# A change to a kernel

A Trainium2 kernel in raw Bass. Each change is traced through the code before it is run; then its result is given, and at the end why.

## The inputs

From the reference program:

~~~python
D_MODEL = 1024
BATCH = 1
SEQ = 512
DEPTH = 2
DEC_BATCH = 8
DEC_SEQ = 4
PAST_LEN = 4096
PAGE_SIZE = 128
D_FF = 2816
ML_HEADS = 4
ML_DK = 128
ML_DV = D_MODEL // ML_HEADS
GLA_HEADS = 4
GLA_DK = 128
GLA_DV = D_MODEL // GLA_HEADS
GLA_RANK = 16
GLA_TAU = 16.0
LRU_WIDTH = D_MODEL
LRU_BLOCKS = 8
LRU_BW = LRU_WIDTH // LRU_BLOCKS
LRU_C = 8.0
CONV_W = 4
CHUNK = 64
N_BRANCH = 3
EPS = 1e-6
ML_QK = ML_HEADS * ML_DK
GLA_QK = GLA_HEADS * GLA_DK
SPLITS = (ML_QK, ML_QK, D_MODEL, D_MODEL, 2 * ML_HEADS, GLA_QK, GLA_QK, D_MODEL, D_MODEL, GLA_RANK, LRU_WIDTH, LRU_WIDTH, N_BRANCH * D_MODEL)
D_IN = ML_QK * 2 + D_MODEL * 2 + 2 * ML_HEADS + GLA_QK * 2 + D_MODEL * 2 + GLA_RANK + LRU_WIDTH * 2 + N_BRANCH * D_MODEL
kernel_name = 'hybrid_mlstm_gla_rglru_macaron_step'
F32 = jnp.float32
~~~

The reference program's inputs, by name, type and shape:

~~~text
x_prompt: float32 [1, 512, 1024]
x_sample: float32 [8, 4, 1024]
state_mlstm_C: float32 [2, 8, 4, 256, 128]
state_mlstm_n: float32 [2, 8, 4, 128]
state_mlstm_m: float32 [2, 8, 4]
state_gla_S: float32 [2, 8, 4, 128, 256]
state_lru_h: float32 [2, 8, 1024]
state_lru_conv: float32 [2, 8, 3, 1024]
norm_ffn1: float32 [2, 1024]
w_ffn1_in: float32 [2, 1024, 5632]
w_ffn1_out: float32 [2, 2816, 1024]
norm_mix: float32 [2, 1024]
w_in: float32 [2, 1024, 11288]
b_ml_if: float32 [2, 8]
g_ml_norm: float32 [2, 1024]
w_gla_lr2: float32 [2, 16, 512]
b_gla_gate: float32 [2, 512]
g_gla_norm: float32 [2, 1024]
w_conv: float32 [2, 4, 1024]
b_conv: float32 [2, 1024]
w_lru_a: float32 [2, 8, 128, 128]
b_lru_a: float32 [2, 1024]
w_lru_i: float32 [2, 8, 128, 128]
b_lru_i: float32 [2, 1024]
lru_lambda: float32 [2, 1024]
w_out: float32 [2, 1024, 1024]
norm_ffn2: float32 [2, 1024]
w_ffn2_in: float32 [2, 1024, 5632]
w_ffn2_out: float32 [2, 2816, 1024]
norm_final: float32 [1024]
~~~

## The kernel

This version passes the check below. Parts that the changes do not touch are left out, as marked.

~~~python
from contextlib import ExitStack
import concourse.bass as bass
from concourse import mybir
F32 = mybir.dt.float32
F32R = mybir.dt.float32r
I32 = mybir.dt.int32
ALU = mybir.AluOpType
ACT = mybir.ActivationFunctionType
ds = bass.ds
P = 128
D = 1024
KT = D // P
DEPTH = 2
T = 512
SEQS, TS = 8, 4
NS = SEQS * TS
N = T + NS
HALF = N // 2
FF = 2816
HEADS = 4
DK = 128
DV = D // HEADS
C = 128
NC = T // C
EPS = 1e-6
NEG = -1e30
LEVELS = [64, 32, 16, 8, 4, 2, 1]
NL = len(LEVELS)
NLS = 2
FF_HALVES = [12, 10]
assert sum(FF_HALVES) * P == FF
W_SLOT = 2048
FFN_BLOCKS = sum(FF_HALVES) + 2 * KT
FFN_TILES = 2 * sum(FF_HALVES) + 2 * KT
HEAD_BLOCKS, HEAD_TILES = 4, 8
LRU_BLOCKS, LRU_TILES = 3, 6
MIX_BLOCKS = 2 * HEADS * HEAD_BLOCKS + KT // 2 * LRU_BLOCKS
GATE_TILES = 2
MIX_TILES = GATE_TILES + 2 * HEADS * HEAD_TILES + KT // 2 * LRU_TILES
OUT_BLOCKS, OUT_TILES = KT // 2, KT
BLK_MIX = FFN_BLOCKS
BLK_OUT = BLK_MIX + MIX_BLOCKS
BLK_FFN2 = BLK_OUT + OUT_BLOCKS
LAYER_BLOCKS = BLK_FFN2 + FFN_BLOCKS
TILE_MIX = FFN_TILES
TILE_OUT = TILE_MIX + MIX_TILES
TILE_FFN2 = TILE_OUT + OUT_TILES
LAYER_TILES = TILE_FFN2 + FFN_TILES
V_MIX, V_FFN2, V_NEXT, V_GML, V_GGLA = 0, 8, 16, 24, 32
V_CONV, V_BCONV, V_BA, V_BI, V_LAM, V_BGLA = 40, 72, 80, 88, 96, 104
V_COLS = 108
V_FIRST = DEPTH * V_COLS
V_ALL = V_FIRST + KT
GATE_W = KT * P
STORES = 2 + HEADS * 3 + HEADS * 2 + 4
def spread(ap, dim, n):
    shape = list(ap.shape)
    shape[dim] = n
    return ap.broadcast_to(shape)
class Chain:
    def __init__(self, eng, sem, ready):
        self.eng, self.sem, self.ready, self.n = eng, sem, ready, 0
        self.spare = eng.alloc_register(f"{sem.name}_spare")
        eng.reg_mov(self.spare, 1)
    def hold(self):
        self.eng.reg_alu(self.spare, self.spare, 1, ALU.max)
    def end(self):
        self.eng.wait_ge(self.ready, self.spare)
    def restart(self):
        self.hold()
        self.eng.sem_clear(self.sem)
        self.n = 0
    def link(self, ins):
        self.n += 1
        ins.then_inc(self.sem, 1)
        self.eng.wait_ge(self.sem, self.n)
CONST_LOADS = 9
def trunk(nc, x_T, w_up1, w_down1, w_mix, w_gates, w_o, w_up2, w_down2, vec, b_if, w_lr2, w_ra, w_ri, consts, level_masks,
          m0, c0, n0, s0, h0, conv0, o_y, o_pc, o_pm, o_ps, o_ph, o_pconv,
          o_sc, o_sn, o_sm, o_ss, o_sh, o_sconv, rows_dram):
    with ExitStack() as ctx:
        def sb(name, shape, dt=F32, where=ctx):
            return where.enter_context(nc.sbuf_tensor(name, shape, dt))
        def sem(name):
            return ctx.enter_context(nc.semaphore(name))
# ... lines 86 to 92 left out
        V = sb("vectors", [P, V_ALL])
        ones = sb("ones", [P, P])
        ident = sb("ident", [P, P])
        eps_t = sb("eps_t", [P, 1])
# ... lines 97 to 106 left out
        nc8 = sb("nc8", [P, DEPTH * KT])
        masks = sb("masks", [P, NL, P], I32)
        neg_p = sb("neg_p", [P, P])
        neg_s = sb("neg_s", [NS, NS])
        seqm = sb("seqm", [NS, SEQS])
        reset = sb("reset", [P, N])
        bif = sb("bif", [HEADS, DEPTH, 2])
        m0t = sb("m0t", [HEADS, DEPTH, SEQS])
        t8 = sb("t8", [P, SEQS])
        m_out = sb("m_out", [HEADS, 1 + SEQS])
        ff = ExitStack()
        hh = sb("hh", [P, FF_HALVES[0], N], F32R, ff)
        hl = sb("hl", [P, FF_HALVES[0], N], F32R, ff)
        gwh, gwl = (t[:, FF_HALVES[1]:FF_HALVES[0], :].rearrange("p t n -> p (t n)")[:, 0:GATE_W] for t in (hh, hl))
        gs = sb("gs", [P, N], where=ff)
        us = sb("us", [P, N], where=ff)
        sg = sb("sg", [P, N], where=ff)
        hp = sb("hp", [P, N], where=ff)
        ff.close()
        merged = sb("merged", [P, KT, N])
        heads = ExitStack()
        qT = sb("qT", [P, N], where=heads)
        kT = sb("kT", [P, N], where=heads)
        qs = sb("qs", [P, N], where=heads)
        val = sb("val", [P, NC + 1, DV + P], where=heads)
        seven = sb("seven", [P, NL, N], where=heads)
        wS = sb("wS", [P, N], where=heads)
        Kw = sb("Kw", [P, NC, P], where=heads)
        Kts = sb("Kts", [NS, P], where=heads)
        Kws = sb("Kws", [NS, SEQS, P], where=heads)
        Cst = sb("Cst", [P, NC, DV + P], where=heads)
        CS = sb("CS", [P, SEQS, DV], where=heads)
        nS = sb("nS", [P, 2, SEQS], where=heads)
        qn = sb("qn", [P, NS], where=heads)
        hsq = sb("hsq", [P, 2, N], where=heads)
        Hh = sb("Hh", [P, 2, N], where=heads)
        Gm = sb("Gm", [P, 2, N], where=heads)
        tg = sb("tg", [P, N], where=heads)
        cols = sb("cols", [P, 8], where=heads)
        lr2 = sb("lr2", [P, P], where=heads)
        heads.close()
        lru = ExitStack()
        mh = sb("mh", [P, KT, N], F32R, lru)
        ml = sb("ml", [P, KT, N], F32R, lru)
        lxp = sb("lxp", [P, 2, T + 3], where=lru)
        lxs = sb("lxs", [P, 2, SEQS, TS + 3], where=lru)
        xc = sb("xc", [P, 2, N], where=lru)
        ii = sb("ii", [P, 2, N], where=lru)
        tt = sb("tt", [P, 2, N], where=lru)
        hseq = sb("hseq", [P, 2, N], where=lru)
        lyg = sb("lyg", [P, 2, N], where=lru)
        wra = sb("wra", [P, KT // 2, P], where=lru)
        wri = sb("wri", [P, KT // 2, P], where=lru)
        h0t = sb("h0t", [P, KT, SEQS], where=lru)
        cv0 = sb("cv0", [P, KT, SEQS, 3], where=lru)
# ... lines 162 to 166 left out
        def psum(name, shape):
            return ctx.enter_context(nc.psum_tensor(name, shape, F32))
        pair = [psum("stream_a", [P, 2, 512]), psum("stream_b", [P, 2, 512])]
        Q = psum("mix", [P, 4, 512])
# ... lines 171 to 176 left out
        tile_free = sem("tile_free")
# ... lines 178 to 194 left out
        state_stored = sem("state_stored")
# ... lines 196 to 200 left out
        a_si, a_exin, a_ex = sem("a_si"), sem("a_exp_in"), sem("a_exp")
        a_scores, a_kw, a_u, a_c = sem("a_scores"), sem("a_weights"), sem("a_update"), sem("a_state")
        a_den, a_out, a_h, a_us = sem("a_denominator"), sem("a_out"), sem("a_h"), sem("a_sample_update")
        a_mean, a_hc, a_sq, a_sqs = sem("a_mean"), sem("a_centred"), sem("a_squares"), sem("a_square_sum")
# ... lines 205 to 218 left out
        RB, SI, EM, Ex = seven[:, 0:4, :], seven[:, 4, :], seven[:, 5, :], seven[:, 6, :]
# ... lines 220 to 222 left out
        def halves(ap):
            return ap.rearrange("p (a b) -> p a b", a=2)
        def banks(p):
            return p[:, :, 0:HALF]
        block = ctx.enter_context(nc.Block())
        @block.sync
        def _(sp):
            sp.dma_start(V[:], vec).then_inc(vec_loaded, 16)
            def load(n, slot, src):
                sp.wait_ge(split_done, n + 1)
                width = src.shape[1]
                sp.dma_start(stage[:, slot, 0:width], src).then_inc(block_loaded[slot], 16)
            def ffn(L, first, w_up, w_down, gates=False):
                n = L * LAYER_BLOCKS + first
                up = down = 0
# ... lines 238 to 266 left out
        def _(pool):
# ... lines 268 to 273 left out
            def split(half_n, through, slot, width):
                pool.wait_ge(block_loaded[slot], half_n * 16 + 16)
                pool.wait_ge(tile_done, through + 2)
                chain.hold()
                w = stage[:, slot, 0:width]
                chain.link(pool.tensor_tensor(wh[:, slot, 0:width], w, spread(zero_t[:], 1, width), ALU.add))
                pool.tensor_tensor(wl[:, slot, 0:width], stage[:, slot, 0:width],
                                   wh[:, slot, 0:width].bitcast(F32), ALU.subtract).then_inc(split_done, 1)
            def run(L, first, blocks, width, first_tile, tiles_each, ahead, before=None):
                half = L * (LAYER_BLOCKS // 2) + first // 2
                t = L * LAYER_TILES + first_tile
                last = t if before is None else L * LAYER_TILES + before
                chain.restart()
                split(half, last - ahead, 0, width)
                split(half, last, 1, width)
                with pool.Fori(1, blocks // 2) as i:
                    chain.restart()
                    for j in range(2):
                        split(half + i, t + (i * 2 + (j - 1)) * tiles_each, j, width)
            def gate_weights(L, free):
                pool.wait_ge(gate_loaded, L * 16 + 16)
                pool.wait_ge(tile_done, L * LAYER_TILES + (free + 2))
                chain.restart()
                chain.link(pool.tensor_tensor(gwh, gstage[:], spread(zero_t[:], 1, GATE_W), ALU.add))
                pool.tensor_tensor(gwl, gstage[:], gwh.bitcast(F32), ALU.subtract).then_inc(gate_split, 1)
            def ffn(L, first, first_tile, ahead, gates=False):
                for half, tiles in enumerate(FF_HALVES):
                    run(L, first, tiles, 2 * D, first_tile, 2, ahead)
                    if gates and half == 1:
                        gate_weights(L, first_tile)
                    run(L, first + tiles, KT, tiles * P, first_tile + 2 * tiles, 1, 2)
                    ahead = 1
                    first += tiles + KT
                    first_tile += 2 * tiles + KT
# ... lines 308 to 315 left out
        def _(pe):
            def three_pass(out, lhs, rhs, first, last):
                (lh, ll), (rh, rl) = lhs, rhs
                for a, b, f, z in ((lh, rh, first, False), (ll, rh, False, False), (lh, rl, False, last)):
                    mm = [pe.matmul(out(h), a(h), b(h), start=f, stop=z) for h in range(2)]
                return mm[-1]
            def block_ready(n):
                pe.wait_ge(split_done, n + 3)
# ... lines 324 to 341 left out
            def norm_squares():
                pe.wait_ge(const_loaded, 16 * CONST_LOADS)
                for h in range(2):
                    mm = pe.matmul(Q[:, h, 0:HALF], ones[:], acc[:, h * HALF:(h + 1) * HALF], start=True, stop=True)
                return mm
            def ffn_in_block(L, n, t, j, norm=None):
                block_ready(n)
                tile(t, 0, KT, 2 * P, 0, weights=(wh[:, j], wl[:, j]), fresh=norm)
                if norm is not None:
                    pe.wait_ge(acc_ready, norm)
                    norm_squares().then_inc(norm_sum, 1)
                tile(t + 1, 1, KT, 2 * P, P, weights=(wh[:, j], wl[:, j]))
            def ffn(L, first, first_tile, h_base, norm):
# ... lines 355 to 357 left out
                for half, tiles in enumerate(FF_HALVES):
# ... lines 359 to 367 left out
                    with pe.Fori(0, KT // 2) as i:
                        for j in range(2):
                            block_ready(i * 2 + (n + j))
                            tile(i * 2 + (t + j), j, tiles, P, 0, act=(hh, hl), weights=(wh[:, j], wl[:, j]),
                                 late=lambda left: pe.wait_ge(h_done, hd - left))
                    n, t = n + KT, t + KT
            def value_tiles(t, j):
                for which, starts in enumerate(([c * C for c in range(NC)], [N - C])):
                    pe.wait_ge(tile_free, t + which + 1)
                    for c, tok in enumerate(starts):
                        out = pair[which][:, c // 2, c % 2 * DV:(c % 2 + 1) * DV]
                        for k in range(KT):
                            for a, b, f, z in ((xh, wh, k == 0, False), (xl, wh, False, False),
                                               (xh, wl, False, k == KT - 1)):
                                mm = pe.matmul(out, a[:, k, tok:tok + C], b[:, j, k * DV:(k + 1) * DV],
                                               start=f, stop=z)
                    mm.then_inc(tile_done, 1)
            def pair_block(n, t, j, after_first=None):
                block_ready(n)
                tile(t, 0, KT, 2 * P, 0, weights=(wh[:, j], wl[:, j]))
                if after_first:
                    after_first()
                tile(t + 1, 1, KT, 2 * P, P, weights=(wh[:, j], wl[:, j]))
            def gate_block(L):
                pe.wait_ge(gate_split, L + 1)
                tile(L * LAYER_TILES + (TILE_MIX + 1), 1, KT, P, 0, weights=(gwh, gwl), count=GATE_TILES,
                     fresh=L * (3 * KT) + 2 * KT)
                pe.wait_ge(acc_ready, L * (3 * KT) + 2 * KT)
                norm_squares()
                for c in range(NC + 1):
                    tok = c * C if c < NC else N - C
                    mm = pe.matmul(Q[:, 2, c:c + 1], acc[:, tok:tok + C], ones[:, 0:1], start=True, stop=True)
                mm.then_inc(norm_sum, 1)
            def sample_states(b_, v, out_col, lhs_of):
                for s_ in range(SEQS):
                    mm = pe.matmul(Q[:, b_, out_col + s_ * TS:out_col + (s_ + 1) * TS], lhs_of(s_, v),
                                   qs[:, T + s_ * TS:T + (s_ + 1) * TS], start=False, stop=s_ == SEQS - 1,
                                   skip_group_check=True)
                return mm
            def sample_updates(pair_, b_, done):
                for e in range(2):
                    mm = pe.matmul(Q[:, b_, e * DV:(e + 1) * DV], Kws[:, 2 * pair_ + e, :], val[0:NS, NC, 0:DV],
                                   start=True, stop=True)
                mm.then_inc(done, 1)
            def column_sum(src, b_, done):
                for h in range(2):
                    mm = pe.matmul(Q[:, b_ + h, 0:HALF], ones[:], src[:, h * HALF:(h + 1) * HALF], start=True, stop=True)
                mm.then_inc(done, 1)
            def mlstm_head(L, i):
                B = L * HEADS + i
# ... lines 418 to 420 left out
                pair_block(n, t, 0)
                block_ready(n + 1)
                value_tiles(t + 2, 1)
                pe.wait_ge(tile_free, t + 4)
                pe.wait_ge(root_done, L * (2 * HEADS) + i + 1)
                pe.wait_ge(head_samples, taken)
                for c in range(NC):
                    sl = slice(c * C, (c + 1) * C)
                    pe.matmul(Q[:, 0, sl], kT[:, sl], qT[:, sl], start=True, stop=True)
                for c in range(NC):
                    sl = slice(c * C, (c + 1) * C)
                    pe.transpose(Q[:, 1, sl], kT[:, sl], ident[:])
                sm = slice(T, N)
                pe.matmul(Q[0:NS, 2, 0:NS], kT[:, sm], qT[:, sm], start=True, stop=True)
                pe.transpose(Q[0:NS, 2, NS:NS + P], kT[:, sm], ident[:])
                pe.wait_ge(a_rows, B * 16 + 16)
                for c in range(NC + 1):
                    m = C if c < NC else NS
                    mm = pe.matmul(Q[0:m, 2, 200 + c:201 + c], RB[0:1, 3, c * C:c * C + m], ones[0:1, 0:1],
                                   start=True, stop=True)
                mm.then_inc(a_scores, 1)
                def updates():
                    pe.wait_ge(a_kw, B + 1)
                    for c in range(NC):
                        pe.matmul(Q[:, c, 0:DV + P], Kw[:, c, :], val[:, c, :], start=True, stop=True).then_inc(a_u, 1)
                pair_block(n + 2, t + 4, 0, updates)
                def over_chunks(v):
                    vs = slice(v * P, (v + 1) * P)
                    for c in range(NC):
                        sl = slice(c * C, (c + 1) * C)
                        mm = pe.matmul(Q[:, v, sl], val[:, c, vs], wS[:, sl], start=True, stop=c == 0)
                        if c:
                            mm = pe.matmul(Q[:, v, sl], Cst[:, c - 1, vs], qs[:, sl], start=False, stop=True)
                    return mm
                pe.wait_ge(a_c, B * NC + NC)
                over_chunks(2)
                pe.wait_ge(a_cs, B * 32 + 32)
                for v in range(3):
                    pe.matmul(Q[:, 3, v * NS:(v + 1) * NS], val[0:NS, NC, v * P:(v + 1) * P], wS[0:NS, sm],
                              start=True, stop=False, skip_group_check=True)
                    if v < 2:
                        sample_states(3, v, v * NS, lambda s_, v_: CS[:, s_, v_ * P:(v_ + 1) * P])
                pe.matmul(Q[:, 3, 2 * NS:3 * NS], ones[:], qn[:], start=False, stop=True, skip_group_check=True)
                pe.matmul(Q[:, 3, 3 * NS:3 * NS + SEQS], Kts[:], Ex[0:NS, T + TS - 1:N:TS],
                          start=True, stop=True).then_inc(a_den, 1)
                over_chunks(0)
                over_chunks(1).then_inc(a_out, 1)
                def mean():
                    pe.wait_ge(a_h, B + 1)
                    column_sum(wS, 0, a_mean)
                    sample_updates(0, 2, a_us)
                    sample_updates(1, 3, a_us)
                pair_block(n + 3, t + 6, 1, mean)
                pe.wait_ge(a_sqs, B + 1)
                column_sum(hsq[:, 0], 0, a_var)
                for e in (2, 3):
                    pe.wait_ge(head_samples, taken + (e - 1))
                    sample_updates(e, e, a_us)
            def gla_head(L, i):
                B = L * HEADS + i
                n = L * LAYER_BLOCKS + i * HEAD_BLOCKS + (BLK_MIX + HEADS * HEAD_BLOCKS)
                t = L * LAYER_TILES + i * HEAD_TILES + (TILE_MIX + GATE_TILES + HEADS * HEAD_TILES)
                pe.wait_ge(b_lr, B * 16 + 16)
                pe.wait_ge(root_done, L * (2 * HEADS) + HEADS + 1 + i)
                for h in range(2):
                    mm = pe.matmul(Q[:, h, 0:HALF], lr2[64:80, :], xg[64:80, h * HALF:(h + 1) * HALF],
                                   start=True, stop=True)
                mm.then_inc(b_z, 1)
                pair_block(n, t, 0)
                block_ready(n + 1)
                value_tiles(t + 2, 1)
                sm = slice(T, N)
                def ring(r):
                    if r >= 4:
                        pe.wait_ge(b_took, B * 10 + (r - 3))
                    return r % 4
                def scores():
                    pe.wait_ge(b_fac, B + 1)
                    for r in range(NL + 1):
                        q = ring(r)
                        for c in range(NC):
                            sl = slice(c * C, (c + 1) * C)
                            lhs, rhs = (kT[:, sl], qT[:, sl]) if r == 0 else (seven[:, r - 1, sl], seven[:, r - 1, sl])
                            mm = pe.matmul(Q[:, q, sl], lhs, rhs, start=True, stop=True)
                        mm.then_inc(b_ring, 1)
                    q = ring(NL + 1)
                    for c in range(NC):
                        sl = slice(c * C, (c + 1) * C)
                        mm = pe.transpose(Q[:, q, sl], kh[:, sl], ident[:])
                    mm.then_inc(b_ring, 1)
                    q = ring(NL + 2)
                    pe.transpose(Q[0:NS, q, P:2 * P], kh[:, sm], ident[:])
                    pe.matmul(Q[0:NS, q, 0:NS], kT[:, sm], qT[:, sm], start=True, stop=True)
                    for e in range(NLS):
                        lv = seven[:, NL - NLS + e, sm]
                        mm = pe.matmul(Q[0:NS, q, (e + 1) * NS:(e + 2) * NS], lv, lv, start=True, stop=True)
                    mm.then_inc(b_ring, 1)
                pair_block(n + 2, t + 4, 0, scores)
                pe.wait_ge(b_took, B * 10 + 10)
                for c in range(NC):
                    pe.matmul(Q[:, c, 0:DV], Kw[:, c, :], val[:, c, 0:DV], start=True, stop=True).then_inc(b_u, 1)
                def outputs():
                    pe.wait_ge(b_c, B * NC + NC)
# ... lines 524 to 550 left out
                def gates(j):
                    if j2 == 0 and j == 0:
                        pe.wait_ge(l_w, L * 64 + i * 32 + 32)
                    pe.wait_ge(l_xc, pr * 2 + (j + 1))
                    pe.wait_ge(l_sig, pr * 2 + (j + 1))
                    for w_, b_ in ((wra, 0), (wri, 2)):
                        for h in range(2):
                            mm = pe.matmul(Q[:, b_ + h, 0:HALF], w_[:, 2 * j2 + j, :], xc[:, j, h * HALF:(h + 1) * HALF],
                                           start=True, stop=True)
                    mm.then_inc(l_ri, 1)
# ... lines 561 to 565 left out
            with pe.Fori(0, DEPTH) as L:
# ... lines 567 to 575 left out
                with pe.Fori(0, OUT_BLOCKS // 2) as i:
                    for j in range(2):
# ... lines 578 to 580 left out
                        for ks in (range(KT - 2), range(KT - 2, KT)) if j == 0 else (range(KT),):
                            for e in range(2):
                                tile(t + e, e, KT, 2 * P, e * P, act=(mh, ml), weights=(wh[:, j], wl[:, j]), ks=ks,
                                     late=lambda left: pe.wait_ge(m_ready, L * KT + (KT - left)))
                ffn(L, BLK_FFN2, TILE_FFN2, sum(FF_HALVES), L * (3 * KT) + 3 * KT)
            pe.wait_ge(acc_ready, DEPTH * 3 * KT + KT)
            norm_squares().then_inc(norm_sum, 1)
        @block.scalar
        def _(act):
# ... lines 590 to 604 left out
            def ln_1p_exp_neg_abs(dst, src, done):
                chain.link(act.activation(dst, src, ACT.Abs))
                chain.link(act.activation(dst, dst, ACT.Exp, scale=-1.0))
                act.activation(dst, dst, ACT.Ln, bias=one_t[0:dst.shape[0], :]).then_inc(done, 1)
            def high_part(m, g_col):
                act.activation(xh[:, m, :], x[:, m, :], ACT.Copy, scale=V[:, ds(g_col, 1)]).then_inc(xh_ready, 1)
# ... lines 611 to 618 left out
            for l in range(DEPTH):
                ln_1p_exp_neg_abs(c8[:, l * KT:(l + 1) * KT],
                                  V[:, l * V_COLS + V_LAM:l * V_COLS + V_LAM + KT], c8_in)
            def norm_root(k, tokens_too=False):
                act.wait_ge(norm_sum, k + 1)
                if tokens_too:
                    act.activation(sdT[:], Q[:, 2, 0:NC + 1], ACT.Sqrt, bias=eps_t[:], scale=1.0 / D)
                act.activation(halves(sd[:]), banks(Q[:, 0:2]), ACT.Sqrt, bias=eps_t[:],
                               scale=1.0 / D).then_inc(sd_ready, 1)
            def tile_taken(t):
                act.wait_ge(tile_free, t + 3)
            def squares(t, m, g_col):
                tile_taken(t)
                high_part(m, g_col)
                act.activation(sq[:], x[:, m, :], ACT.Square).then_inc(sq_ready, 1)
# ... lines 634 to 647 left out
            def gate_tiles(t):
                for v in range(2):
                    tile_taken(t + v)
                    act.activation(Gm[:, v, :], tg[:], ACT.Sigmoid).then_inc(gate_act, 1)
                for v in range(2):
                    yield
                    tile_taken(t + 2 + v)
                    act.activation(tg[:], tg[:], ACT.Sigmoid).then_inc(gate_act, 1)
            def head_root():
                act.activation(halves(hsq[:, 1, :]), banks(Q[:, 0:2]), ACT.Sqrt, bias=eps_t[:],
                               scale=1.0 / DV).then_inc(root_done, 1)
            def mlstm_head(L, i):
                B = L * HEADS + i
                t = L * LAYER_TILES + i * HEAD_TILES + (TILE_MIX + GATE_TILES)
                stored = L * (16 * STORES) + i * 48 + 32
                act.dma_start(RB.rearrange("p a b -> p (a b)"),
                              spread(rows_dram[ds(i, 1), :], 0, P)).then_inc(a_rows, 16)
                act.wait_ge(a_rows, B * 16 + 16)
                act.activation(SI, RB[:, 1, :], ACT.Exp)
                act.activation(EM, RB[:, 2, :], ACT.Exp).then_inc(a_si, 1)
                act.wait_ge(state_stored, stored)
                act.dma_start(CS[:], c0[L, i]).then_inc(a_cs, 16)
                act.dma_start(nS[:, 0, :], n0[L, i]).then_inc(a_cs, 16)
                act.wait_ge(a_exin, B + 1)
                for c in range(NC):
                    sl = slice(c * C, (c + 1) * C)
                    act.activation(Ex[:, sl], Ex[:, sl], ACT.Exp, bias=cols[:, c:c + 1])
                act.activation(Ex[0:NS, T:N], Ex[0:NS, T:N], ACT.Exp, bias=cols[0:NS, NC:NC + 1]).then_inc(a_ex, 1)
                gates = gate_tiles(t + 4)
                next(gates)
                act.wait_ge(a_c, B * NC + NC)
                act.dma_start(o_pc[L, i], Cst[:, NC - 1, 0:DV + 1]).then_inc(state_stored, 16)
                next(gates)
                act.wait_ge(a_hc, B + 1)
                act.activation(hsq[:], Hh[:], ACT.Square).then_inc(a_sq, 1)
                next(gates, None)
                act.wait_ge(a_var, B + 1)
                head_root()
                act.wait_ge(head_samples, L * (8 * HEADS) + i * 4 + 5)
                act.dma_start(o_sc[L, i], CS[:]).then_inc(state_stored, 16)
                act.dma_start(o_sn[L, i], nS[:, 1, :]).then_inc(state_stored, 16)
            def gla_head(L, i, last=False):
                B = L * HEADS + i
# ... lines 691 to 707 left out
                act.wait_ge(b_c, B * NC + NC)
                act.dma_start(o_ps[L, i], Cst[:, NC - 1, 0:DV]).then_inc(state_stored, 16)
                next(gates)
                act.wait_ge(b_h, B + 1)
# ... lines 712 to 733 left out
                def gelu(v):
                    tile_taken(t + 2 + v)
                    act.activation(lyg[:, v, :], lyg[:, v, :], ACT.Gelu_apprx_tanh).then_inc(l_act, 1)
# ... lines 737 to 780 left out
        def _(dve):
# ... lines 782 to 785 left out
            def tile_ready(t):
                dve.wait_ge(tile_done, t + 3)
            def take(t, slot, dst, scale=None):
                tile_ready(t)
                if scale is None:
                    ins = tt_(halves(dst), banks(pair[slot]), rs2, ALU.mult)
                else:
                    ins = stt(halves(dst), banks(pair[slot]), scale, rs2, ALU.mult, ALU.mult)
                ins.then_inc(tile_free, 1)
                dve.wait_ge(tile_free, t + 3)
            def prepare(m, g_col, n_sq):
                dve.wait_ge(xh_ready, n_sq + 1)
                stt(xl[:, m, :], x[:, m, :], V[:, ds(g_col, 1)], xh[:, m, :].bitcast(F32), ALU.mult, ALU.subtract)
                dve.wait_ge(sq_ready, n_sq + 1)
                tt_(acc[:], acc[:], sq[:], ALU.add).then_inc(acc_ready, 1)
                dve.wait_ge(acc_ready, n_sq + 1)
            def residual(t, slot, m, scale):
                tile_ready(t)
                stt(halves(x[:, m, :]), banks(pair[slot]), scale, halves(x[:, m, :]),
                    ALU.mult, ALU.add).then_inc(tile_free, 1)
                dve.wait_ge(tile_free, t + 3)
            def clear_acc():
                chain.restart()
                link(dve.memset(acc[:], 0.0))
            def reciprocal_norm(k):
                dve.wait_ge(sd_ready, k + 1)
                chain.restart()
                link(dve.reciprocal(rstd[:], sd[:]))
# ... lines 814 to 862 left out
            def gate_rows(L):
                R = [merged[0:HEADS, r, :] for r in range(KT)]
                tile_ready(L * LAYER_TILES + (TILE_MIX + 1))
                g = banks(pair[1])
                link(tt_(halves(R[4]), g[0:HEADS], rs2[0:HEADS], ALU.mult))
                link(tt_(halves(R[5]), g[32:32 + HEADS], rs2[32:32 + HEADS], ALU.mult))
                tt_(halves(glr), g[64:80], rs2[64:80], ALU.mult).then_inc(tile_free, 1)
                link(ts_(R[4], R[4], bif[:, ds(L, 1), 0], None, ALU.add))
                ts_(R[5], R[5], bif[:, ds(L, 1), 1], None, ALU.add).then_inc(gate_in, 1)
                dve.wait_ge(gate_ln, L + 1)
                link(stt(R[7], R[5], 0.0, R[6], ALU.min, ALU.subtract))
                link(dve.tensor_tensor_scan(R[5], reset[0:HEADS, :], R[7], 0.0, ALU.mult, ALU.add))
                link(tt_(R[3], R[4], R[5], ALU.subtract))
                take(L * LAYER_TILES + (TILE_MIX + GATE_TILES), 0, qT[:])
                m0_ = m0t[:, ds(L, 1), :].rearrange("p a s -> p (a s)")
                link(tt_(t8[0:HEADS, :], R[7][:, T:N:TS], m0_, ALU.add))
                link(dve.tensor_copy(R[6], R[7]))
                link(dve.memset(R[6][:, T:N:TS], NEG))
                link(dve.tensor_copy(R[0], R[4]))
                link(tt_(R[0][:, T:N:TS], R[4][:, T:N:TS], t8[0:HEADS, :], ALU.max))
                link(dve.tensor_tensor_scan(R[7], R[6], R[0], 0.0, ALU.add, ALU.max))
                link(ts_(R[2], R[7], -1.0, None, ALU.mult))
                link(tt_(R[0], R[5], R[7], ALU.subtract))
                link(dve.tensor_copy(R[1][:, 0:C], R[0][:, 0:C]))
                for c in range(1, NC):
                    link(ts_(R[1][:, c * C:(c + 1) * C], R[0][:, c * C:(c + 1) * C], R[7][:, c * C - 1:c * C],
                             None, ALU.add))
                sv = [r[:, T:N].rearrange("p (s t) -> p s t", t=TS) for r in R]
                link(tt_(sv[1], sv[0], spread(m0_.unsqueeze(2), 2, TS), ALU.add))
                link(dve.tensor_copy(m_out[:, 0:1], R[7][:, T - 1:T]))
                dve.tensor_copy(m_out[:, 1:], R[7][:, T + TS - 1:N:TS]).then_inc(rows_ready, 1)
                take(L * LAYER_TILES + (TILE_MIX + GATE_TILES + 1), 1, kT[:], DK ** -0.5)
            def take_values(t):
                take_prompt_values(t)
                take_sample_values(t + 1)
            def take_prompt_values(t):
                tile_ready(t)
                tt_(val[:, 0:NC, 0:DV], pair[0][:].rearrange("p a (b v) -> p (a b) v", b=2),
                    spread(rstdT[:, 0:NC].unsqueeze(2), 2, DV), ALU.mult).then_inc(tile_free, 1)
                dve.wait_ge(tile_free, t + 3)
            def take_sample_values(t):
                tile_ready(t)
                ts_(val[0:NS, NC, 0:DV], pair[1][C - NS:C, 0, 0:DV], rstdT[C - NS:C, NC:NC + 1], None,
                    ALU.mult).then_inc(tile_free, 1)
                dve.wait_ge(tile_free, t + 3)
            def take_gate(L, i, t, slot, v, acts, kind, g_col, between=None):
                take(t, slot, tg[:])
                if between:
                    between()
                dve.wait_ge(gate_act, acts + 1)
                if kind == "silu":
                    link(tt_(Gm[:, v, :], Gm[:, v, :], tg[:], ALU.mult))
                if kind == "branch":
                    link(stt(Gm[:, v, :], Gm[:, v, :], V[:, ds(g_col, 1)], tg[:], ALU.mult, ALU.mult))
            def states(c_, width, dec, b_of, up, done, base):
                dve.wait_ge(up, base + (c_ + 1))
                src = Q[:, b_of(c_), 0:width]
                if c_ == 0:
                    ins = dve.tensor_copy(Cst[:, 0, 0:width], src)
                else:
                    ins = stt(Cst[:, c_, 0:width], Cst[:, c_ - 1, 0:width], dec(c_), src, ALU.mult, ALU.add)
                ins.then_inc(done, 1)
                dve.wait_ge(done, base + (c_ + 1))
            def sample_states(decay, pair_, b_, updated, B, number):
                dve.wait_ge(updated, B * 4 + (pair_ + 1))
                for e in range(2):
                    s_ = 2 * pair_ + e
                    k = T + s_ * TS + TS - 1
                    ins = stt(CS[:, s_, :], CS[:, s_, :], decay[:, k:k + 1], Q[:, b_, e * DV:(e + 1) * DV],
                              ALU.mult, ALU.add)
                ins.then_inc(head_samples, 1)
                dve.wait_ge(head_samples, number * 4 + (pair_ + 2))
            def square_sum(squared, k, done):
                dve.wait_ge(squared, k + 1)
                tt_(hsq[:, 0, :], hsq[:, 0, :], hsq[:, 1, :], ALU.add).then_inc(done, 1)
                dve.wait_ge(done, k + 1)
            def merge_head(i, first, number, done=None):
                dve.wait_ge(root_done, number + 2)
                link(dve.reciprocal(hsq[:, 1, :], hsq[:, 1, :]))
                r = spread(hsq[:, 1, :].unsqueeze(1), 1, 2)
                mo_ = merged[:, ds(i * 2, 2), :]
                if first:
                    link(tt_(mo_, Hh[:], r, ALU.mult))
                else:
                    link(tt_(Hh[:], Hh[:], r, ALU.mult))
                    ins = tt_(mo_, mo_, Hh[:], ALU.add)
                    if done is None:
                        link(ins)
                    else:
                        ins.then_inc(done, 1)
            def mlstm_head(L, i, first=False):
                B = L * HEADS + i
# ... lines 955 to 964 left out
                dve.wait_ge(a_si, B + 1)
                link(tt_(qs[:], qT[:], SI, ALU.mult))
                if not first:
                    take_values(t + 2)
                link(tt_(Ex[:, 0:T].rearrange("p (c t) -> p c t", c=NC),
                         RB[:, 0, 0:T].rearrange("p (c t) -> p c t", c=NC),
                         spread(neg_p[:].unsqueeze(1), 1, NC), ALU.add))
                link(tt_(Ex[0:NS, T:N], RB[0:NS, 0, T:N], neg_s[:], ALU.add))
                dve.wait_ge(a_scores, B + 1)
                link(dve.tensor_copy(cols[0:NS, NC:NC + 1], Q[0:NS, 2, 200 + NC:201 + NC]))
                dve.tensor_copy(cols[:, 0:NC], Q[:, 2, 200:200 + NC]).then_inc(a_exin, 1)
                dve.wait_ge(a_ex, B + 1)
                exv = Ex[:, 0:T].rearrange("p (c t) -> p c t", c=NC)
                link(tt_(wS[:, 0:T], Ex[:, 0:T], Q[:, 0, :], ALU.mult))
                link(tt_(wS[0:NS, T:N], Ex[0:NS, T:N], Q[0:NS, 2, 0:NS], ALU.mult))
                link(tt_(Kw[:], Q[:, 1, :].rearrange("p (c t) -> p c t", c=NC),
                         spread(exv[:, :, C - 1:C], 2, P), ALU.mult))
                link(dve.tensor_copy(Kts[:], Q[0:NS, 2, NS:NS + P]))
                tt_(Kws[:], spread(Kts[:].unsqueeze(1), 1, SEQS),
                    spread(Ex[0:NS, T + TS - 1:N:TS].unsqueeze(2), 2, P), ALU.mult).then_inc(a_kw, 1)
                dve.wait_ge(a_cs, B * 32 + 32)
                link(tt_(qn[:].rearrange("p (s t) -> p s t", t=TS), qs[:, T:N].rearrange("p (s t) -> p s t", t=TS),
                         spread(nS[:, 0, :].unsqueeze(2), 2, TS), ALU.mult))
                take_gate(L, i, t + 4, 0, 0, acts, "sigmoid", None)
                for c in range(NC):
                    states(c, DV + P, lambda c: SI[:, c * C + C - 1:(c + 1) * C], lambda c: c, a_u, a_c, B * NC)
                if not first:
                    merge_head(i - 1, True, number - 1)
                take_gate(L, i, t + 5, 1, 1, acts + 1, "sigmoid", None)
                dve.wait_ge(a_den, B + 1)
                for sl, den in ((slice(0, T), Q[:, 2, :]), (slice(T, N), Q[:, 3, 2 * NS:3 * NS])):
                    link(stt(tg[:, sl], den, -1.0, EM[:, sl], ALU.mult, ALU.max))
                    link(tt_(tg[:, sl], tg[:, sl], den, ALU.max))
                link(dve.reciprocal(tg[:], tg[:]))
                link(tt_(nS[:, 1, :], nS[:, 0, :], SI[:, T + TS - 1:N:TS], ALU.mult))
                link(tt_(Hh[:, :, T:N], Q[:, 3, 0:2 * NS].rearrange("p (v t) -> p v t", v=2),
                         spread(tg[:, T:N].unsqueeze(1), 1, 2), ALU.mult))
                link(tt_(nS[:, 1, :], nS[:, 1, :], Q[:, 3, 3 * NS:3 * NS + SEQS], ALU.add))
                dve.wait_ge(a_out, B + 1)
                link(tt_(Hh[:, :, 0:T], Q[:, 0:2, :], spread(tg[:, 0:T].unsqueeze(1), 1, 2), ALU.mult))
                tt_(wS[:], Hh[:, 0, :], Hh[:, 1, :], ALU.add).then_inc(a_h, 1)
                take_gate(L, i, t + 6, 0, 0, acts + 2, "branch", gcol)
                dve.wait_ge(a_mean, B + 1)
                for v in range(2):
                    ins = stt(halves(Hh[:, v, :]), banks(Q[:, 0:2]), -1.0 / DV, halves(Hh[:, v, :]), ALU.mult, ALU.add)
                ins.then_inc(a_hc, 1)
                sample_states(SI, 0, 2, a_us, B, number)
                sample_states(SI, 1, 3, a_us, B, number)
                square_sum(a_sq, B, a_sqs)
                take_gate(L, i, t + 7, 1, 1, acts + 3, "branch", gcol + 1)
                link(tt_(Hh[:], Hh[:], Gm[:], ALU.mult))
                sample_states(SI, 2, 2, a_us, B, number)
                sample_states(SI, 3, 3, a_us, B, number)
            def gla_head(L, i, first=False):
                B = L * HEADS + i
# ... lines 1020 to 1032 left out
                for l in range(NL):
                    h_ = LEVELS[l]
                    m_ = N if l >= NL - NLS else T
                    bv = bc[:, 0:m_].rearrange("p (n a h) -> p n a h", a=2, h=h_)
                    ev = seven[:, l, 0:m_].rearrange("p (n a h) -> p n a h", a=2, h=h_)
                    mid = spread(bv[:, :, 0, h_ - 1:h_], 2, h_)
                    tt_(ev[:, :, 1, :], bv[:, :, 1, :], mid, ALU.subtract)
                    ins = tt_(ev[:, :, 0, :], mid, bv[:, :, 0, :], ALU.subtract)
                link(ins)
                bp = bc[:, 0:T].rearrange("p (c t) -> p c t", c=NC)
                bs = bc[:, T:N].rearrange("p (c t) -> p c t", c=SEQS)
                tt_(kh[:, 0:T].rearrange("p (c t) -> p c t", c=NC), spread(bp[:, :, C - 1:C], 2, C), bp, ALU.subtract)
                tt_(kh[:, T:N].rearrange("p (c t) -> p c t", c=SEQS), spread(bs[:, :, TS - 1:TS], 2, TS), bs,
                    ALU.subtract).then_inc(b_diff, 1)
                take(t + 1, 1, kT[:])
                dve.wait_ge(b_exp, B + 1)
                for l in range(NL):
                    if l == NL // 2:
                        take_prompt_values(t + 2)
                    h_ = LEVELS[l]
                    m_ = N if l >= NL - NLS else T
                    ev = seven[:, l, 0:m_].rearrange("p (n a h) -> p n a h", a=2, h=h_)
                    for a, src in ((1, qT), (0, kT)):
# ... lines 1056 to 1062 left out
                def ring(r):
                    dve.wait_ge(b_ring, B * 10 + (r + 1))
                def level(r):
                    ring(r)
                    av = wS[:, 0:T].rearrange("p (c t) -> p c t", c=NC)
                    src = Q[:, r % 4, :].rearrange("p (c t) -> p c t", c=NC)
                    if r == 0:
                        ins = tt_(av, src, spread(ident[:].unsqueeze(1), 1, NC), ALU.mult)
                    else:
                        chain.hold()
                        ins = dve.copy_predicated(av, spread(masks[:, r - 1, :].unsqueeze(1), 1, NC), src)
                    ins.then_inc(b_took, 1)
                    dve.wait_ge(b_took, B * 10 + (r + 1))
                for r in range(NL + 1):
                    level(r)
                ring(8)
                dve.tensor_copy(Kw[:], Q[:, 0, :].rearrange("p (c t) -> p c t", c=NC)).then_inc(b_took, 1)
                ring(9)
                As = wS[0:NS, T:N]
# ... lines 1082 to 1084 left out
                tt_(Kws[:], spread(Q[0:NS, 1, P:2 * P].unsqueeze(1), 1, SEQS),
                    spread(seqm[:].unsqueeze(2), 2, P), ALU.mult).then_inc(b_took, 1)
                take_gate(L, i, t + 5, 1, 1, acts + 1, "silu", None)
                for c in range(NC):
# ... lines 1089 to 1105 left out
                def at(j):
                    return i * 4 + (2 * j2 + j)
                def take_x(j):
                    tile_ready(t + j)
                    tt_(lxp[:, j, 3:3 + HALF], pair[j][:, 0, 0:HALF], rstd[:, 0:HALF], ALU.mult)
                    tt_(lxp[:, j, 3 + HALF:3 + T], pair[j][:, 1, 0:T - HALF], rstd[:, HALF:T], ALU.mult)
                    tt_(lxs[:, j, :, 3:3 + TS],
                        pair[j][:, 1, T - HALF:HALF].rearrange("p (s t) -> p s t", t=TS),
                        rstd[:, T:N].rearrange("p (s t) -> p s t", t=TS), ALU.mult).then_inc(tile_free, 1)
                    dve.wait_ge(tile_free, t + (j + 3))
                    dve.wait_ge(l_vec, L * 32 + 32)
                    link(dve.tensor_copy(lxs[:, j, :, 0:3], cv0[:, at(j), :, :]))
# ... lines 1118 to 1148 left out
                def take_y(v):
                    take(t + 2 + v, v, lyg[:, v, :])
# ... lines 1151 to 1155 left out
                recur(0)
                take_y(1)
                take(t + 4, 0, tt[:, 0])
                recur(1)
                take(t + 5, 1, tt[:, 1])
                for v in range(2):
                    dve.wait_ge(l_act, pr * 4 + (3 + v))
                    link(tt_(tt[:, v], tt[:, v], lyg[:, v, :], ALU.mult))
                    link(tt_(tt[:, v], tt[:, v], hseq[:, v, :], ALU.mult))
                    link(tt_(tt[:, v], tt[:, v], merged[:, at(v), :], ALU.add))
                    link(dve.tensor_copy(mh[:, at(v), :], tt[:, v]))
                    tt_(ml[:, at(v), :], tt[:, v], mh[:, at(v), :].bitcast(F32), ALU.subtract).then_inc(m_ready, 1)
                    dve.wait_ge(m_ready, pr * 2 + (v + 1))
                dve.memset(t8[:], 0.0).then_inc(lru_done, 1)
                dve.wait_ge(lru_done, pr + 2)
            with dve.Fori(0, DEPTH) as L:
                ffn(L, 0, 0, L * 3, L * V_COLS + V_MIX)
                dve.memset(t8[:], 0.0).then_inc(tile_free, 1)
                dve.wait_ge(tile_free, L * LAYER_TILES + (TILE_MIX + 3))
                reciprocal_norm(L * 3 + 1)
                link(dve.reciprocal(rstdT[:], sdT[:]))
                gate_rows(L)
                dve.wait_ge(rows_ready, L + 1)
                chain.restart()
                link(dve.memset(val[:, :, DV:DV + P], 1.0))
                mlstm_head(L, 0, first=True)
                chain.hold()
                with dve.Fori(1, HEADS) as i:
                    mlstm_head(L, i)
                gla_head(L, 0, first=True)
                chain.hold()
                with dve.Fori(1, HEADS) as i:
                    gla_head(L, i)
                chain.restart()
                merge_head(HEADS - 1, False, L * (2 * HEADS) + (2 * HEADS - 1), heads_done)
                dve.wait_ge(heads_done, L + 1)
                link(dve.memset(lxp[:, :, 0:3], 0.0))
                with dve.Fori(0, KT // 4) as i:
                    lru_pair(L, i, 0)
                    lru_pair(L, i, 1)
                clear_acc()
                with dve.Fori(0, KT // 2) as i:
                    chain.restart()
                    for j in range(2):
                        residual(L * LAYER_TILES + i * 2 + (TILE_OUT + j), j, i * 2 + j, 1.0)
                        prepare(i * 2 + j, L * V_COLS + i * 2 + (V_FFN2 + j), L * (3 * KT) + i * 2 + (2 * KT + j))
                dve.wait_ge(state_stored, L * (16 * STORES) + 16 * STORES)
                ffn(L, TILE_FFN2, sum(FF_HALVES), L * 3 + 2, L * V_COLS + V_NEXT)
            reciprocal_norm(3 * DEPTH)
# ... lines 1205 to 1208 left out
def _layout(inputs):
# ... lines 1210 to 1215 left out
    def up(w):
        w = w.reshape(DEPTH, KT, P, 2, FF // P, P)
        return w.transpose(0, 4, 2, 1, 3, 5).reshape(DEPTH, FF // P, P, 2 * D)
    def down(w):
        w = w.reshape(DEPTH, FF // P, P, KT, P).transpose(0, 3, 2, 1, 4)
        b = np.zeros((DEPTH, 2 * KT, P, FF_HALVES[0] * P), f)
        first = 0
        for h, n in enumerate(FF_HALVES):
            b[:, h * KT:(h + 1) * KT, :, 0:n * P] = w[:, :, :, first:first + n].reshape(DEPTH, KT, P, n * P)
            first += n
        return b
    def blocks(w):
        n = w.shape[2] // (2 * P)
        return w.reshape(DEPTH, KT, P, n, 2 * P).transpose(0, 3, 2, 1, 4).reshape(DEPTH, n, P, 2 * D)
# ... lines 1230 to 1235 left out
    for q, k, v, o, br in ((mq, mk, mv, mo, 0), (gq, gk, gv, gg, 1)):
        for h in range(HEADS):
            c1, c2 = slice(h * DK, (h + 1) * DK), slice(h * DV, (h + 1) * DV)
            order += [q[..., c1], k[..., c1], v[..., c2], o[..., c2], mg[..., br * D + h * DV:br * D + (h + 1) * DV]]
    for j in range(KT // 2):
        c2 = slice(j * 2 * P, (j + 1) * 2 * P)
# ... lines 1242 to 1247 left out
    def feat(v):
        return v.reshape(DEPTH, -1, P).transpose(0, 2, 1)
# ... lines 1250 to 1279 left out
_OUTS = {
# ... lines 1281 to 1285 left out
def kernel(**inputs):
# ... lines 1287 to 1292 left out
    for name, v in _layout(inputs).items():
        arrays[f"in_{name}"] = v
        args[name] = nc.dram_tensor(f"in_{name}", v.shape, mb.dt.from_np(v.dtype), kind="ExternalInput").ap()
    for name, shape in _OUTS.items():
        args[name] = nc.dram_tensor(f"out_{name}", shape, mb.dt.float32, kind="ExternalOutput").ap()
    args["rows_dram"] = nc.dram_tensor("rows_scratch", (HEADS, 4 * N), mb.dt.float32, kind="Internal").ap()
# ... lines 1299 to 1314 left out
~~~

## The check

Each version is built for the chip and then run in the instruction-level simulator with its race detector on. The run must end, and the outputs must be finite and agree with the reference within bounds. A version can fail by a data race, a semaphore race, a deadlock, NaN or inf, wrong values, a read of memory that it has not written, or a refusal by the build. The simulator fills memory that was never written with NaN and refuses most reads of bytes that still belong to an earlier tile.

## Change 1, to the kernel above

~~~diff
--- before.py
+++ after.py
@@ -128,13 +128,13 @@
         qT = sb("qT", [P, N], where=heads)
         kT = sb("kT", [P, N], where=heads)
         qs = sb("qs", [P, N], where=heads)
-        val = sb("val", [P, NC + 1, DV + P], where=heads)
+        val = sb("val", [P, NC + 1, DV + 1], where=heads)
         seven = sb("seven", [P, NL, N], where=heads)
         wS = sb("wS", [P, N], where=heads)
         Kw = sb("Kw", [P, NC, P], where=heads)
         Kts = sb("Kts", [NS, P], where=heads)
         Kws = sb("Kws", [NS, SEQS, P], where=heads)
-        Cst = sb("Cst", [P, NC, DV + P], where=heads)
+        Cst = sb("Cst", [P, NC, DV + 1], where=heads)
         CS = sb("CS", [P, SEQS, DV], where=heads)
         nS = sb("nS", [P, 2, SEQS], where=heads)
         qn = sb("qn", [P, NS], where=heads)
@@ -442,21 +442,24 @@
                 def updates():
                     pe.wait_ge(a_kw, B + 1)
                     for c in range(NC):
-                        pe.matmul(Q[:, c, 0:DV + P], Kw[:, c, :], val[:, c, :], start=True, stop=True).then_inc(a_u, 1)
+                        pe.matmul(Q[:, c, 0:DV + 1], Kw[:, c, :], val[:, c, :], start=True, stop=True).then_inc(a_u, 1)
                 pair_block(n + 2, t + 4, 0, updates)
                 def over_chunks(v):
                     vs = slice(v * P, (v + 1) * P)
                     for c in range(NC):
                         sl = slice(c * C, (c + 1) * C)
-                        mm = pe.matmul(Q[:, v, sl], val[:, c, vs], wS[:, sl], start=True, stop=c == 0)
+                        here = val[:, c, vs] if v < 2 else ones[:]
+                        mm = pe.matmul(Q[:, v, sl], here, wS[:, sl], start=True, stop=c == 0)
                         if c:
-                            mm = pe.matmul(Q[:, v, sl], Cst[:, c - 1, vs], qs[:, sl], start=False, stop=True)
+                            before = Cst[:, c - 1, vs] if v < 2 else spread(Cst[:, c - 1, DV:DV + 1], 1, P)
+                            mm = pe.matmul(Q[:, v, sl], before, qs[:, sl], start=False, stop=True)
                     return mm
                 pe.wait_ge(a_c, B * NC + NC)
                 over_chunks(2)
                 pe.wait_ge(a_cs, B * 32 + 32)
                 for v in range(3):
-                    pe.matmul(Q[:, 3, v * NS:(v + 1) * NS], val[0:NS, NC, v * P:(v + 1) * P], wS[0:NS, sm],
+                    here = val[0:NS, NC, v * P:(v + 1) * P] if v < 2 else ones[0:NS, :]
+                    pe.matmul(Q[:, 3, v * NS:(v + 1) * NS], here, wS[0:NS, sm],
                               start=True, stop=False, skip_group_check=True)
                     if v < 2:
                         sample_states(3, v, v * NS, lambda s_, v_: CS[:, s_, v_ * P:(v_ + 1) * P])
@@ -987,7 +990,7 @@
                          spread(nS[:, 0, :].unsqueeze(2), 2, TS), ALU.mult))
                 take_gate(L, i, t + 4, 0, 0, acts, "sigmoid", None)
                 for c in range(NC):
-                    states(c, DV + P, lambda c: SI[:, c * C + C - 1:(c + 1) * C], lambda c: c, a_u, a_c, B * NC)
+                    states(c, DV + 1, lambda c: SI[:, c * C + C - 1:(c + 1) * C], lambda c: c, a_u, a_c, B * NC)
                 if not first:
                     merge_head(i - 1, True, number - 1)
                 take_gate(L, i, t + 5, 1, 1, acts + 1, "sigmoid", None)
@@ -1177,7 +1180,7 @@
                 gate_rows(L)
                 dve.wait_ge(rows_ready, L + 1)
                 chain.restart()
-                link(dve.memset(val[:, :, DV:DV + P], 1.0))
+                link(dve.memset(val[:, :, DV:DV + 1], 1.0))
                 mlstm_head(L, 0, first=True)
                 chain.hold()
                 with dve.Fori(1, HEADS) as i:
~~~

### Trace

**Step 1. The hunks, in order.**
- Hunk 1: `val` goes from [P, 5, 384] to [P, 5, 257], and `Cst` from [P, 4, 384] to [P, 4, 257]. Both are in the `heads` stack, so every later `heads` tensor moves.
- Hunk 2, `updates`: the output becomes `Q[:, c, 0:257]`, with moving operand `val[:, c, :]`.
- Hunk 2, `over_chunks(2)`: the stationary operands become `ones[:]` and a step-0 spread of `Cst[:, c-1, 256]`. Bank 2 is the target.
- Hunk 2, samples, v = 2: the stationary operand is `ones[0:NS, :]`. Bank 3 is the target.
- Hunk 3: the `states` width is DV + 1.
- Hunk 4: the memset covers one column, 256.

No semaphore changes.

**Step 2. Widths and the update matmul.** `val[:, c, :]` has 257 columns and `Q[:, c, 0:257]` has 257 fp32 = 1028 bytes, inside a 2 KiB bank. K is 128 from `Kw[:, c, :]`. `states` reads `Q[:, c, 0:257]` and writes `Cst[:, c, 0:257]`: c = 0 is a copy, c = 1 to 3 use `Cst[:, c - 1, 0:257]`. Shapes agree. The counts of `a_u` (one per c) and `a_c` are untouched. `o_pc` takes `Cst[:, NC - 1, 0:DV + 1]`, the whole row, in bounds.

**Step 3. Who writes column 256?** `link(dve.memset(val[:, :, DV:DV + 1], 1.0))` runs once per layer, before head 0. `take_prompt_values` and `take_sample_values` write `0:DV` only, so the ones last through four mLSTM heads. The memset precedes `a_kw` on the same engine, and PE waits on that before `updates`. GLA reads only `val[..., 0:DV]` and `Cst[..., 0:DV]` on printed lines. Closed.

**Step 4. Is the denominator the same?** Before, columns 256 to 383 of `val` were all 1.0, so `Cst` held 128 equal columns there. Now `ones[:]` and the step-0 read give the same 128x128 stationary matrices. c = 0 uses start and stop together; c = 1 opens with `ones` and adds `Cst[:, 0, 256]`; c = 3 adds `Cst[:, 2, 256]`. For samples, `ones[0:NS, :]` is [32, 128] against `wS[0:NS, sm]` [32, 32], both from partition 0. `ones` is loaded behind `const_loaded`, which PE met in `norm_squares`. The step-0 pattern stays within one partition row; the Trainium skill gives weight column steps from -1023 to 1024 for its fast weight path and states no bar on a zero step. Values agree.

**Step 5. Does moving the `heads` tensors matter?** `ff.close()` and `heads.close()` make three overlays share bytes. Offsets count from the start of `hh`; small alignment padding is ignored.
- `merged`: 8·544·4 = 17408, so `heads` and `lru` both begin at 17408.
- `lru`: `mh` to 34816, `ml` to 52224, `lxp` (4120) to 56344, `lxs` (448) to 56792, `xc` to 61144, `ii` to 65496, `tt` to 69848, `hseq` to 74200, `lyg` to 78552, `wra` to 80600, `wri` to 82648, `h0t` and `cv0` to 83672.
- `heads` before: `val` 23936–31616, `seven` to 46848, `wS` to 49024, `Kw` to 51072, `Kts` to 51584, `Kws` to 55680, `Cst` 55680–61824, `CS` 61824–70016, later `lr2` 85472–85984.
- `heads` after: `val` to 29076, `seven` to 44308, `wS` to 46484, `Kw` to 48532, `Kts` to 49044, `Kws` to 53140, `Cst` 53140–57252, `CS` 57252–65444, `tg` 78692–80868, `lr2` 80900–81412.

Growth is negative, so space is no issue.

**Step 6. Against `ff`.** `gs`, `us`, `sg`, `hp` lie at 52224–60928. `CS` now meets `sg` and `hp`, where it met neither. `CS` is loaded by `act.dma_start(CS[:], c0[L, i])` after `a_rows`, long after the first FFN's tiles. Before the second FFN, `dve.wait_ge(state_stored, L * (16 * STORES) + 16 * STORES)` covers every store. That direction closes on the wait.

**Step 7. Against `lru`: the last prompt-state store.** `act.dma_start(o_ps[L, i], Cst[:, NC - 1, 0:DV])` reads chunk 3.
- Before: 55680 + 3·1536 = 60288 to 61312, under `xc[1]` and the start of `ii`.
- After: 53140 + 3·1028 = 56224 to 57248, under the last 30 words of `lxp[1]`, all of `lxs`, and the start of `xc[0]`.

What orders the DMA of head 3 before those writes? `take_x(0)` does `tile_ready(t + j)`, writes `lxp`, writes `lxs[:, j, :, 3:3 + TS]`, waits `tile_free`, and only then `dve.wait_ge(l_vec, L * 32 + 32)`. So `lxs` is written before that wait. Ahead of it Vector has `merge_head(..., heads_done)`, its own increment, and the `lxp` memset. `tile_done` comes from PE, which waits on no store in any printed line. `state_stored` on the Vector queue is printed only after the LRU pairs. The Trainium skill says a DMA's data is known finished only by its full semaphore count; issue from Activation orders nothing.

An ordering could still come through Vector waiting on Activation (`root_done` of head 3), had Activation waited for that store first. Those lines of `gla_head` (712 to 733) are left out, so that route is unsettled. In `mlstm_head` the store is awaited only by a following head's `stored` wait, and head 3 of GLA has no following head.

**Step 8. The sample-state store.** In the mLSTM head, `CS` is stored at the end. GLA's counterpart is left out, but STORES counts HEADS·2 for it. The old `CS` lay under `ii`, `tt`, `hseq`; the new one lies under `xc` and `ii`. `xc` is written earlier than most of these and formerly met no `CS` byte. It follows the `l_vec` wait, and what the `l_vec` loads themselves wait for is left out. This is a second possible exposure.

**Step 9. `lr2` and `tg` against `wra`, `wri`.** `lr2` formerly ended beyond `lru`; now it lies under `wri`. `wri` formerly sat under `Gm`, so its load already had to follow the last GLA head, and `lr2` is read at that head's start by the matmul behind `b_z`. `tg` under `wra` ends with the same head. The next layer's `lr2` load is left out; nothing printed shows it early.

**Step 10. Weighing.** Arithmetic, bounds, initialisation and counts hold. The change silently re-lays the overlays. The worst new overlap is the last `o_ps` store of `Cst` chunk 3 against `lxs` in `take_x`, written ahead of the only printed `l_vec` wait. No printed line orders them, though a left-out wait might. The forecast is a data race in the first LRU pair; a pass would rest on an unseen store wait inside the last GLA head.

Verdict before the run: it fails with a data race (chance of passing: 42 in 100).

### Result

The version failed with a data race.

~~~text
RaceCondition: Single-core race (core 0)
WRITE(lxs) without proper synchronization with prior op READ(Cst) that updates state_stored to 336, but this WRITE only waited on state_stored >= 320. The prior op is SDMA packets on HWDGE queue of Activation (qActDynamicHW) engines 0,1,2,3,4,5,6,7,8,9,10,11,12,13,14,15 (#52 on engine 0).
Prior Instruction I-6016 : ACT DMACopy out=[dt.float32@out_o_ps_set:R[Activation_tmp_6014][[256, 128], [1, 256]], R64[Activation_bcreg1_lo:Activation_bcreg1_hi]] in=[dt.float32@Cst_set+771:[[1028, 128], [1, 256]], R64[Activation_bcreg1_lo:Activation_bcreg1_hi]] queue=qActDynamicHW mode=Copy oob_is_err=True cce_op=AluOpType.bypass single_packet=False ant_dge_precooked=True  update:S[state_stored]+=16
Current Instruction I-7862 : DVE TensorTensor out=[dt.float32@lxs_set+3:[[112, 128], [7, 8], [1, 4]]] in=[dt.float32@stream_a_set+752:[[1024, 128], [1, 32]], dt.float32@rstd_set+512:[[544, 128], [1, 32]]] op=AluOpType.mult  update:S[tile_free]++1
~~~

## Trying a fix

Step 7 found this: READ(Cst) is head 3's `o_ps` store, raising `state_stored` to 336, and WRITE(lxs) is in `take_x`, behind 320. Vector must wait for 352, which also counts the sample store of step 8, since increments of two stores may interleave.

~~~diff
--- before.py
+++ after.py
@@ -1193,4 +1193,5 @@
                 merge_head(HEADS - 1, False, L * (2 * HEADS) + (2 * HEADS - 1), heads_done)
                 dve.wait_ge(heads_done, L + 1)
+                dve.wait_ge(state_stored, L * (16 * STORES) + 16 * (STORES - 4))
                 link(dve.memset(lxp[:, :, 0:3], 0.0))
                 with dve.Fori(0, KT // 4) as i:
~~~

All 22 stores before the LRU stores then end before Vector writes `lxp`, `lxs` or `xc`; the shrunken tensors stay. The four remaining stores likely read LRU results, so their increments follow the wait. Deadlock would need head 3's sample store to be issued after Activation's LRU work, which is unlikely. A left-out `lr2`, `wra` or `wri` load could still race with its new overlay partner. A pass is more likely than not. Chance of passing: 77 in 100.

The patched version passed the check.

The run confirms that Vector's wait for the layer's first 22 stores (352 in the first layer), before it writes `lxp` or `lxs`, closes the reported pair; the patched version was not run on a chip. It cures the fault and keeps the whole change. It gives up the overlap of head 3's two stores with Vector's first LRU work. The `lxp` memset meets no stored byte, so the wait could follow it. That the last four stores read LRU results was guessed from left-out lines.

## Why change 1 failed

The rule that decides is the Trainium skill's: a DMA has finished only at its full semaphore count. Before the change, chunk 3 lay under `xc[1]` and `ii`. Their writes are left out, but should follow `dve.wait_ge(l_vec, L * 32 + 32)`, since they need what `take_x` gives. They were likely ordered through it, but the loads behind it are left out too. On a chip the store could send `lxs` values to `out_o_ps`; much work separates the two, so actual harm is unclear.

The trace in hindsight. Step 7 decided it, with "56224 to 57248" and the write ahead of the `l_vec` wait; recounting gives the same addresses. It left open a wait in the unseen lines of `gla_head`, and the message settles that only 320 had been awaited. Step 8 gives `HEADS * 2` in `STORES` to the sample store alone, but it counts that store and `o_ps` for each head. The sample-state store over `xc` is not named by the message; in the patched version that overlap remains, but the wait for 352 takes that store in too. Step 9's next `lr2` load still rests on unseen lines, and the passing run reported no race there.

To carry over. When a tensor in an overlaid stack shrinks, recompute the addresses of all tensors after it, and check each access that may still be running, a DMA load or store above all, against the first conflicting access to its new overlay partner. A wait that guarded the old partner may come after the new one is written.
